# Transformer block with hybrid attention, gated branches and gated feed-forward layer

A Trainium2 kernel in Tile, and a series of changes to it. Each change is traced through the code, then its result is given.

The kernel runs one transformer block over 256 rows in two row tiles of 128. Each fp32 operand of a projection is split by ScalarE and VectorE into `hi` and `lo` F32R parts, and TensorE adds three products of them in PSUM; some column pairs use a seven-product block scheme (`project_pair`). Attention outputs collect in `o_raw`, whose words hold the raw transposed input `x_raw` at the start. Normalisation, transposes and attention are generators in two FIFO queues, `stages` and `slow_stages`, advanced from the weight loops, while `behind` attaches a step to a given weight split. Dependencies between instructions follow the order in which the code writes them, and `tc.keep_in_program_order` pins chosen instructions.

## The inputs

The reference program's inputs, by name, type and shape:

~~~text
x: float32 [1, 256, 2048]
g_mix: float32 [1, 2048]
w_in: float32 [1, 2048, 12288]
q_gain: float32 [1, 12, 128]
k_gain: float32 [1, 12, 128]
w_branch: float32 [1, 2048, 2048]
w_out: float32 [1, 2048, 2048]
g_ffn: float32 [1, 2048]
w_gu: float32 [1, 2048, 11264]
w_down: float32 [1, 5632, 2048]
rel_bias: float32 [32, 12]
~~~

## The kernel

This version passes the check below. Parts that the changes do not touch are left out, as marked.

~~~python
from contextlib import ExitStack
import numpy as np
import concourse.bass as bass
import concourse.tile as tile
from concourse import mybir
from concourse._compat import with_exitstack
F32 = mybir.dt.float32
F32R = mybir.dt.float32r
U16 = mybir.dt.uint16
AF = mybir.ActivationFunctionType
ALU = mybir.AluOpType
AX = mybir.AxisListType
PSUM = bass.MemoryType.PSUM
DRAM = bass.MemoryType.DRAM
P = 128
D = 2048
S = 256
NT = S // P
KT = D // P
HD = 128
H_A, H_B, H_C = 4, 6, 6
NH = H_A + H_B + H_C
H_SOFT = H_B + H_C
D_FF = 5632
NF = D_FF // P
NB = 512
EPS = 1e-6
SCALE = HD ** -0.5
N_BUCKETS = 32
MAX_DISTANCE = 2048
NEG = -1e30
NDIST = 3 * P
PAR_AT = (0, KT, 2 * KT, 2 * KT + H_SOFT, 2 * KT + 2 * H_SOFT)
NPAR = PAR_AT[-1]
def distance_tables():
# ... lines 36 to 46 left out
    extra = np.concatenate([np.tile(causal, (H_B, 1)), np.tile(dilated, (H_C, 1))])
    return onehot, extra.astype(np.float32)
@with_exitstack
def hybrid_block(ctx: ExitStack, tc: tile.TileContext, x, rel_bias, w_in, w_branch, w_out, w_gu, w_down, xT, gains,
# ... lines 51 to 54 left out
    consts = ctx.enter_context(tc.tile_pool(name="consts", bufs=1))
    small = ctx.enter_context(tc.tile_pool(name="small", bufs=2))
    acc = ctx.enter_context(tc.tile_pool(name="acc", bufs=2, space=PSUM))
    tr = ctx.enter_context(tc.tile_pool(name="tr", bufs=2, space=PSUM))
    pat = ExitStack()
    att = pat.enter_context(tc.tile_pool(name="att", bufs=1, space=PSUM))
    dram = ctx.enter_context(tc.tile_pool(name="dram", bufs=1, space=DRAM))
    consts.tile([P, 344], F32, name="fill")
    par = consts.tile([P, NPAR], F32, name="par")
    nc.scalar.dma_start(par, gains)
    g1, g2, q_gain, k_gain = (par[:, a:b] for a, b in zip(PAR_AT, PAR_AT[1:]))
    ident = consts.tile([P, P], F32, name="ident")
# ... lines 67 to 69 left out
    def pool(stack, name, side, bufs=1):
        return stack.enter_context(tc.tile_pool(name=name, bufs=bufs, side=side, reuse_waits="tile"))
    h2_stack, ph1, pm, pgx = ExitStack(), ExitStack(), ExitStack(), ExitStack()
    LINE = 512
    pool(ctx, "rim", "right").tile([P, (LINE - 32) // 4], F32, name="rim")
    wpool = pool(ctx, "wpool", "right", 5)
    scratch = pool(ctx, "scratch", "right", 12)
    gx = pool(pgx, "gx", "right", 2)
    def half_kb(dt=F32):
        return scratch.tile([P, NB], dt, name="sc")
    turn = ["ps", "qs"]
    def banks():
        turn.reverse()
        return [acc.tile([P, NB], F32, name=turn[1]) for _ in range(2)]
    def fetch(dst, src):
        tc.keep_in_program_order(nc.sync.dma_start(dst, src))
    def split(hi, lo, src, pin=False):
        for op in nc.scalar.copy(hi, src), nc.vector.tensor_sub(lo, src, hi.bitcast(F32)):
            if pin:
                tc.keep_in_program_order(op)
    def raw_weights(w, row0, c, col0):
        raw = wpool.tile([P, 2, NB], F32, name="w_raw", bufs=4)
        src = w[row0 + c * P: row0 + (c + 2) * P, col0: col0 + NB].rearrange("(k p) n -> p k n", p=P)
        return raw, nc.sync.dma_start(raw, src)
    split_count = [0]
    at_split = {}
    def after_split():
        split_count[0] += 1
        for step in at_split.pop(split_count[0], ()):
            step()
    def behind(n, step, *args):
        at_split.setdefault(n, []).append(lambda: step(*args))
    def weights(w, row0, k0, nk, col0):
        for c in range(k0, nk, 2):
            raw = raw_weights(w, row0, c, col0)[0]
            hi = wpool.tile([P, 2, NB], F32R, name="w_hi")
            lo = wpool.tile([P, 2, NB], F32R, name="w_lo")
            split(hi, lo, raw)
            after_split()
            for k in range(2):
                yield c + k, hi[:, k, :], lo[:, k, :]
    stages, slow_stages = [], []
    def advance(queue):
        while queue:
            try:
                next(queue[0])
                return
            except StopIteration:
                queue.pop(0)
    def finish_stages(queue):
        while queue:
            advance(queue)
    def project(acts, k0, w, row0, nk, col0, ps=None, done=0, last=1):
        ps = ps or banks()
        held = []
        for k, w_hi, w_lo in weights(w, row0, done, nk, col0):
            if k:
                advance(stages)
            if k % 2 == 0 and k:
                advance(slow_stages)
            held.append((k, w_hi, w_lo))
            if k < nk - last or k == nk - 1:
                for t in range(NT):
                    for kk, hi, lo in held:
                        product(ps[t], *acts.plain(t, k0 + kk), hi, lo, kk == 0, kk == nk - 1)
                held = []
        return ps
    def by_turns(ps, w):
        return ps.rearrange("p (j l) -> p j l", l=2), w.rearrange("p (l j) -> p j l", l=2)
    def product(ps, ah, al, wh, wl, start=False, stop=False):
        how = dict(skip_group_check=True)
        (ps, wh), (_, wl) = by_turns(ps, wh), by_turns(ps, wl)
        nc.tensor.matmul(ps, ah, wh, start=start, stop=False, **how)
        nc.tensor.matmul(ps, ah, wl, start=False, stop=False, **how)
        nc.tensor.matmul(ps, al, wh, start=False, stop=stop, **how)
    def rsqrt_mean(dst, ss, n, cols, engine=nc.vector):
        v = small.tile([P, cols], F32, name=f"rs_v{cols}")
        engine.tensor_scalar(v, ss, 1.0 / n, EPS, op0=ALU.mult, op1=ALU.add)
        y = small.tile([P, cols], F32, name=f"rs_y{cols}")
        nc.scalar.activation(y, v, AF.Ln)
        nc.scalar.activation(y, y, AF.Exp, scale=-0.5)
        t = small.tile([P, cols], F32, name=f"rs_t{cols}")
        for it in range(2):
            engine.tensor_mul(t, y, y)
            engine.tensor_mul(t, t, v)
            engine.tensor_scalar(t, t, -0.5, 1.5, op0=ALU.mult, op1=ALU.add)
            engine.tensor_mul(dst if it else y, y, t)
    def transpose4(src):
        pt = tr.tile([P, 4, P], F32, name="tr")
        for i in range(4):
            nc.tensor.transpose(pt[:, i, :], src[:, i * P:(i + 1) * P], ident)
        return pt
    class Columns:
        def __init__(self, pl, name, nk):
            self.hi, self.lo = (pl.tile([P, nk, S], F32R, name=f"{name}_{n}") for n in ("hi", "lo"))
        def put(self, c, t, src, pin=False):
            k, q = slice(4 * c, 4 * c + 4), slice(t * P, (t + 1) * P)
            split(self.hi[:, k, q], self.lo[:, k, q], src, pin)
        def plain(self, t, k):
            return self.hi[:, k, t * P:(t + 1) * P], self.lo[:, k, t * P:(t + 1) * P]
    def sums(t0, t1, pin=False):
        a11, a12, a21, a22 = (a[:, 2 * kh:2 * kh + 2, :] for a in (t0, t1) for kh in range(2))
        first = nc.vector.tensor_sub(a22, a21, a22)
        if pin:
            tc.keep_in_program_order(first)
        nc.vector.tensor_sub(a21, a11, a21)
        nc.vector.tensor_sub(a11, a22, a11)
        nc.vector.tensor_add(a12, a12, a11)
    SUM_AT = {3: (1, 0), 5: (1, 1), 6: (0, 0), 7: (0, 1)}
    class Sums:
        def __init__(self, pl, name, wc, alloc=True):
            self.wc, self.name, self.s = wc, name, {}
            if alloc:
                for c in wc:
                    self.place(pl, c)
        def place(self, pl, c):
            self.s[c] = [pl.tile([P, 4, S], F32R, name=f"{self.name}_s{n}{c}") for n in ("hi", "lo")]
        def put_sums(self, c, t0, t1, whole=None):
            sums(t0, t1)
            if whole is not None:
                split(*self.s[c], whole)
            else:
                for t, a in enumerate((t0, t1)):
                    split(*[x[:, :, t * P:(t + 1) * P] for x in self.s[c]], a)
        def form(self, f, c, j):
            if f in SUM_AT:
                kh, t = SUM_AT[f]
                return [x[:, 2 * kh + j, t * P:(t + 1) * P] for x in self.s[c]]
            return self.plain(*{1: (0, 4 * c + j), 2: (0, 4 * c + 2 + j), 4: (1, 4 * c + 2 + j)}[f])
    class Chunks(Sums):
        def __init__(self, pl, name, n, wc, alloc=True):
            super().__init__(pl, name, wc, False)
            self.t = {}
            if alloc:
                for c in range(n):
                    self.place(pl, c)
        def place(self, pl, c):
            if c in self.wc:
                super().place(pl, c)
                self.t[c] = [[pl.tile(sh, F32R, name=f"{self.name}_{t}{n}{c}") for n in ("hi", "lo")]
                             for t, sh in enumerate(([P, 4, P], [P, 2, P]))]
            else:
                self.t[c] = [pl.tile([P, 4, S], F32R, name=f"{self.name}_{n}{c}") for n in ("hi", "lo")]
        def put(self, c, t, src, pin=False):
            if c in self.wc:
                split(*self.t[c][t], src[:, 2:4] if t else src, pin)
            else:
                split(*[x[:, :, t * P:(t + 1) * P] for x in self.t[c]], src, pin)
        def plain(self, t, k):
            c, i = k // 4, k % 4
            if c in self.wc:
                return [x[:, i - 2 if t else i] for x in self.t[c][t]]
            return [x[:, i, t * P:(t + 1) * P] for x in self.t[c]]
    class Both(Sums):
        def __init__(self, pl, cols, wc):
            super().__init__(pl, "b", wc)
            self.plain = cols.plain
    WC = (0, 1)
    def load(w, k, col0, pl=None, pin=False):
        raw = pl.tile([P, 2, NB], F32, name="g_raw", bufs=6 if pl is gx else 4) if pl else wpool.tile([P, 2, NB], F32, name="w_raw", bufs=4)
        (nc.sync.dma_start if w is w_down and not pin else fetch)(raw, w[k * P:(k + 2) * P, col0:col0 + NB].rearrange("(k p) n -> p k n", p=P))
        return raw
    def parts(src):
        hi = wpool.tile([P, 2, NB], F32R, name="w_hi")
        lo = wpool.tile([P, 2, NB], F32R, name="w_lo")
        split(hi, lo, src)
        advance(stages)
        in_pairs[0] += 1
        if in_pairs[0] % 2:
            advance(slow_stages)
        after_split()
        return hi, lo
    in_pairs = [0]
    def snapshot(ps):
        sb = half_kb()
        nc.scalar.copy(sb, ps)
        return sb
    def add_into(dsts, srcs):
        for d, a in zip(dsts, srcs):
            tc.keep_in_program_order(nc.vector.tensor_add(d, d, a))
    def quarter(acts, w, kh, col0):
        return [load(w, 4 * c + 2 * kh, col0, gx) for c in acts.wc]
    def begin_pair(acts, w, colA, colB, seed=False):
        b11, b12 = (quarter(acts, w, 0, col0) for col0 in (colA, colB))
        p11 = [parts(b) for b in b11]
        u = [gx.tile([P, 2, NB], F32, name="u") for _ in acts.wc]
        for a, b, d in zip(b11, b12, u):
            nc.vector.tensor_add(d, a, b)
        if w is w_in:
            for c, b in zip(acts.wc, b12):
                rows = w[(4 * c + 2) * P:(4 * c + 4) * P, colB:colB + NB].rearrange("(k p) n -> p k n", p=P)
                tc.keep_in_program_order(nc.gpsimd.dma_start(b, rows, accum_op=ALU.add))
        b21 = quarter(acts, w, 1, colA)
        return p11, b12, u, b21, [parts(b) for b in (u if seed else b21)], seed
    def project_pair(acts, w, colA, colB, begun=None, nxt=None):
        cols = (colA, colB)
        X, Y = banks()
        Z, V = others()
        def form(ps, f, srcs, start, stop, split=False):
            for i, c in enumerate(acts.wc):
                wh, wl = srcs[i] if split else parts(srcs[i])
                for j in range(2):
                    product(ps, *acts.form(f, c, j), wh[:, j], wl[:, j], start and i + j == 0,
                            stop and i + j == len(acts.wc))
        def rest(n, k, p0, p1, start=False, stop=False, raw=None):
            wh, wl = parts(raw or load(w, k, cols[n]))
            for t, ps in ((1, p1), (0, p0)):
                for j in range(2):
                    product(ps, *acts.plain(t, k + j), wh[:, j], wl[:, j], bool(start and t == 1 and j == 0), stop and j == 1)
# ... lines 279 to 286 left out
        else:
# ... lines 288 to 290 left out
            z5 = snapshot(Z)
        first = [load(w, k, cols[1]) for k in ks[:2]]
        b22 = quarter(acts, w, 1, colB)
        rest(1, ks[0], Z, V, start=not seed, raw=first[0])
        rest(1, ks[1], Z, V, raw=first[1])
        add_into(u, b22)
        form(X, 6, u, False, True)
        x2 = snapshot(X)
        rest(1, ks[2], Z, V)
        if w is not w_in:
            add_into(b12, b22)
        form(X, 7, b12, False, True)
        x3 = snapshot(X)
        rest(1, ks[3], Z, V, stop=True)
        if seed:
            nc.vector.tensor_sub(x3, V, x3)
            c22 = x3
        else:
            nc.vector.tensor_sub(z5, z5, x3)
            c22 = half_kb()
            nc.vector.tensor_add(c22, V, z5)
        form(Z, 3, b22, False, True)
# ... lines 313 to 326 left out
    def idle(n):
        nothing = tr.tile([P, NB], F32, name="tr")
        ones = nc.const_aps.tensor(1.0, [P, NB], mybir.dt.bfloat16)
        for _ in range(n):
            tc.keep_in_program_order(nc.tensor.matmul(nothing, ones[:, :P], ones, start=True, stop=True))
    x1 = dram.tile([NT, P, D], F32, name="x1")
    p1 = pool(ph1, "p1", "left")
    o_raw = p1.tile([P, NH, S], F32, name="o_raw")
    h = Columns(p1, "h", KT)
    hs = Both(p1, h, WC)
    pa = pool(pat, "pa", "left", 2)
    def load_x(c, queue):
        xc = [half_kb() for _ in range(NT)]
        for t in range(NT):
            queue(xc[t], x[t * P:(t + 1) * P, c * NB:(c + 1) * NB])
        return xc
    def squares(xc, dst, c):
        for t in range(NT):
            nc.scalar.activation(half_kb(), xc[t], AF.Square, accum_out=dst[:, t, c:c + 1])
    ss1 = small.tile([P, NT, 4], F32, name="ss1", bufs=1)
    rstd = small.tile([P, NT], F32, name="rstd", bufs=1)
    gq = consts.tile([P, H_SOFT], F32, name="gq")
    V0 = 2 * NH * HD
    G0 = 3 * NH * HD + D + NB
    ONE_BY_ONE, BOTH = 4, 8
    x_raw = o_raw
    def fetch_x(k, n):
        fetch(x_raw[:, k:k + n, :], xT[:, k:k + n, :])
    def pairs_of_rows(k, col):
        return w_in[k * P:(k + 2) * P, col:col + NB].rearrange("(k p) n -> p k n", p=P)
    RAW = {(k, col): wpool.tile([P, 2, NB], F32, name="w_raw", bufs=4) for k in range(0, ONE_BY_ONE, 2) for col in (V0, G0)}
# ... lines 358 to 367 left out
    def x_high(k):
        nc.scalar.activation(h.hi[:, k, :], x_raw[:, k, :], AF.Copy, scale=g1[:, k:k + 1])
    def x_low(k):
        return nc.vector.scalar_tensor_tensor(h.lo[:, k, :], x_raw[:, k, :], g1[:, k:k + 1], h.hi[:, k, :].bitcast(F32),
                                       op0=ALU.mult, op1=ALU.subtract)
    first_banks = {V0: banks(), G0: banks()}
    how = dict(skip_group_check=True, stop=False)
    def first_products(col, k, hi, lo):
        for n, w in ((0, hi), (1, hi), (0, lo)):
            for t in range(NT):
                out, cols = by_turns(first_banks[col][t], w[:, k % 2])
                nc.tensor.matmul(out, h.plain(t, k)[n], cols, start=k + n == 0 and w is hi, **how)
    with tc.manual_schedule(engines={mybir.EngineType.PE, mybir.EngineType.DVE, mybir.EngineType.Activation}):
        for k in range(ONE_BY_ONE):
            if k % 2 == 0:
                words = {col: [wpool.tile([P, 2, NB], F32R, name=n) for n in ("w_hi", "w_lo")] for col in (V0, G0)}
# ... lines 384 to 395 left out
    def rest_of_x():
        for k in range(BOTH, KT):
            x_high(k)
            tc.keep_in_program_order(x_low(k))
            if k % 2 == 0:
                rows.append(load_x(len(rows), fetch))
            if k in (12, 13, 15):
                squares(rows[(12, 13, 15).index(k)], ss1, (12, 13, 15).index(k))
            yield
    def first_norm():
        for c in range(3, 4):
            squares(rows[c], ss1, c)
            yield
        sst = small.tile([P, NT], F32, name="sst", bufs=1)
        nc.vector.tensor_reduce(sst, ss1, op=ALU.add, axis=AX.X)
        rsqrt_mean(rstd, sst, D, NT, nc.gpsimd)
        yield
    rest = [rest_of_x()]
    for k in range(ONE_BY_ONE, BOTH, 2):
        for n in range(2):
            x_high(k + n)
            x_low(k + n)
        for col in (V0, G0):
            raw = wpool.tile([P, 2, NB], F32, name="w_raw", bufs=4)
            fetch(raw, pairs_of_rows(k, col))
            hi, lo = (wpool.tile([P, 2, NB], F32R, name=n) for n in ("w_hi", "w_lo"))
            split(hi, lo, raw)
            after_split()
            for n in range(2):
                first_products(col, k + n, hi, lo)
            if k + 2 == BOTH or 0:
                for _ in range(1):
                    advance(rest)
        if k == ONE_BY_ONE:
            for n in (BOTH, BOTH + 4):
                fetch_x(n, 4)
    def sums_of_h():
        yield
        yield
        for c in WC:
            chunk = x_raw[:, 4 * c:4 * c + 4, :]
            tc.keep_in_program_order(nc.vector.tensor_mul(chunk, chunk, g1[:, 4 * c:4 * c + 4, None].to_broadcast([P, 4, S])))
            yield
            sums(*(chunk[:, :, t * P:(t + 1) * P] for t in range(NT)), True)
            yield
            split(*hs.s[c], chunk)
            yield
    stages.extend((*rest, first_norm()))
    slow_stages.append(sums_of_h())
    def keep_before(blk, fill=0.0):
        nc.gpsimd.affine_select(out=blk, in_=blk, compare_op=ALU.is_gt, fill=fill, base=0,
                                pattern=[[0, 2], [1, P]], channel_multiplier=-1)
    signs = half_kb()
    nc.gpsimd.memset(signs[:, :2 * P], -1.0)
    nc.gpsimd.affine_select(out=signs[:, :P], in_=signs[:, :P], compare_op=ALU.is_gt, fill=0.0, base=0,
                            pattern=[[-1, P]], channel_multiplier=1)
    neg = pa.tile([P, 2 * P], F32R, name="neg", bufs=1)
    nc.scalar.copy(neg, signs[:, :2 * P])
    neg_after, neg_ones = neg[:, :P], neg[:, P:]
    vec = dram.tile([H_SOFT, NDIST], F32, name="vec")
    def parameters():
# ... lines 457 to 466 left out
        pb = tr.tile([P, 4 * P], F32, name="tr")
# ... lines 468 to 475 left out
    stages.append(parameters())
    def backwards(a):
        return a[..., ::-1]
    W0, W1 = 2 * S, 2 * P
    def diag_blocks(a):
        return (a[:, 0:W0].rearrange("p (h q) -> p h q", h=2)[:, :, 0:P],
                a[:, W0:W0 + W1].rearrange("p (h q) -> p h q", h=2))
    def finish(h0, po):
        nc.scalar.copy(o_raw[:, h0:h0 + 2, :], po)
    def stick_breaking(hl, qT, kT, v):
        z = att.tile([P, 2 * NB], F32, name="att")
# ... lines 487 to 492 left out
        l = pa.tile([P, n], F32, name="p", bufs=1)
# ... lines 494 to 496 left out
        sp = pa.tile([P, n], F32, name="pT", bufs=1)
        sp_hi = pa.tile([P, n], F32R, name="sp_hi", bufs=1)
        lo = half_kb(F32R), pa.tile([P, W1], F32R, name="sp_lo", bufs=1)
# ... lines 500 to 512 left out
        c = att.tile([P, 2 * NB], F32, name="att")
# ... lines 514 to 523 left out
        po = tr.tile([P, 2, S], F32, name="tr")
# ... lines 525 to 530 left out
    def softmax_pair(h0, hl, qT, kT, v, bias):
        s = att.tile([P, 2 * NB], F32, name="att")
# ... lines 533 to 538 left out
        p = pa.tile([P, n], F32, name="p", bufs=1)
# ... lines 540 to 543 left out
        st = pa.tile([P, 3, 4], F32, name="sm_st")
# ... lines 545 to 556 left out
        pT2 = pa.tile([P, 6 * P], F32, name="pT", bufs=1)
        pTs = [pT2[:, :3 * P], pT2[:, 3 * P:]]
        for i in range(2):
            pt = tr.tile([P, 4 * P], F32, name="tr")
# ... lines 561 to 567 left out
        po = tr.tile([P, 2, S], F32, name="tr")
        for i in range(2):
            cols = slice((hl + i) * HD, (hl + i + 1) * HD)
            nc.tensor.matmul(po[:, i, :], v[:, 0, cols], pTs[i][:, 0:S], start=True, stop=False)
            nc.tensor.matmul(po[:, i, P:S], v[:, 1, cols], pTs[i][:, S:3 * P], start=False, stop=True)
        finish(h0, po)
    def turn_out(src, room):
        halves = room[:, NB:].bitcast(U16).rearrange("p (b n) -> p b n", b=2)
        tc.keep_in_program_order(nc.scalar.copy(halves, src.bitcast(U16).rearrange("p (n b) -> p b n", b=2)))
        turned = room[:, :NB].bitcast(U16).rearrange("p (k q) -> p k q", k=8)
        tc.keep_in_program_order(nc.scalar.dma_start_transpose(turned, halves.rearrange("p b n -> p (b n)")))
    def turn_in(room):
        words = room[:, NB:]
        turned = room[:, :NB].bitcast(U16).rearrange("p (b k q) -> p b k q", b=2, k=4)
        tc.keep_in_program_order(nc.scalar.copy(words.bitcast(U16).rearrange("p (k q b) -> p b k q", b=2, k=4), turned))
        return words.rearrange("p (k q) -> p k q", k=4)
    joined = []
    def rows_to_columns(g, sbs, dst):
        if g:
            ss = pa.tile([P, 4 * NT * 2], F32, name="ss", bufs=1)
            for i, sb in enumerate(sbs):
                junk = half_kb()
                for hd in range(4):
                    cols = slice(hd * HD, (hd + 1) * HD)
                    nc.scalar.activation(
                        junk[:, cols], sb[:, cols], AF.Square, accum_out=ss[:, 4 * i + hd:4 * i + hd + 1])
                yield
            rr = pa.tile([P, 4 * NT * 2], F32, name="rr", bufs=1)
            rsqrt_mean(rr, ss, HD, 4 * NT * 2)
            yield
        for i, sb in enumerate(sbs):
            if g:
                sb3 = sb.rearrange("p (h d) -> p h d", h=4)
                nc.vector.tensor_mul(sb3, sb3, rr[:, 4 * i:4 * i + 4, None].to_broadcast([P, 4, HD]))
                for _ in range(3):
                    yield
            j, t = divmod(i, NT)
            pt = transpose4(sb)
            d = dst[j][:, :, t * P:(t + 1) * P]
            if j == 0 and g:
                hs = 4 * g - H_A
                nc.vector.tensor_mul(d, backwards(pt), gq[:, hs:hs + 4, None].to_broadcast([P, 4, P]))
            else:
                nc.scalar.copy(d, pt)
            joined.append(j)
        yield
    def until_joined(g):
        while len(joined) < 4 * (g + 1):
            yield
    def attention(g, qT, kT, v):
        biases = []
        if g:
            for hl in (0, 2):
                bias = pa.tile([P, 2, S], F32, name="bias")
# ... lines 622 to 630 left out
    gate_mem = dram.tile([3, 4, NT, P, NB], F32, name="gate_mem")
    def opened(gt, src, t):
        return nc.scalar.activation(gt, src, AF.Sigmoid, scale=rstd[:, t:t + 1])
    def keep_gate(c, b, srcs):
        for t in reversed(range(NT)):
            gt = kept[c, b][t] if (c, b) in kept else half_kb()
            if (c, b) in unopened:
                nc.scalar.copy(gt, srcs[t])
            else:
                opened(gt, srcs[t], t)
            if (c, b) not in kept:
                nc.gpsimd.dma_start(gate_mem[b, c, t], gt)
    heads = {}
    def keep_v(g, ps):
        heads["v", g] = v = pa.tile([P, NT, NB], F32, name="v")
        def scaled():
            for t in range(NT):
                nc.scalar.activation(v[:, t, :], ps[t], AF.Copy, scale=rstd[:, t:t + 1])
            yield
        if g:
            finish_stages([scaled()])
        else:
            stages.append(scaled())
    def attend(g):
        slow_stages.append(until_joined(g))
        slow_stages.append(attention(g, *heads["qk", g], heads["v", g]))
        slow_stages.append(mark(g))
    done = []
    def mark(g):
        done.append(g)
        return
        yield
    def finish_heads(g):
        while g not in done:
            advance(slow_stages)
    def keep_qk(g, q0, q1, k0, k1):
        sbs = []
        if not g:
            q_scale = small.tile([P, NT], F32, name="sst", bufs=1)
# ... lines 670 to 674 left out
        heads["qk", g] = qkT = [pa.tile([P, 4, S], F32, name=f"{n}T") for n in "qk"]
        if g:
            stages.append(rows_to_columns(g, sbs, qkT))
        else:
            slow_stages.append(rows_to_columns(g, sbs, qkT))
            slow_stages.append(attention(g, *qkT, heads["v", g]))
            slow_stages.append(mark(g))
    chunks = [(c, b) for c in range(4) for b in range(3)]
    chunks = chunks[4:] + chunks[:4]
    unopened = chunks[:2]
    rooms = [o_raw[:, k:k + 4, :].rearrange("p k q -> p (k q)") for k in range(0, NH, 4)]
    def keep_in(rooms, first, second):
        kept[first], kept[second] = ([room[:, n:n + NB] for room in rooms] for n in (0, NB))
    kept = {}
    keep_in(rooms[:2], (0, 0), (0, 1))
    units = [("v", 0), ("gate", chunks[0]), ("qk", 0), ("qk", 1), ("vv", (1, 2)), ("qk", 2), ("qk", 3),
             ("vg", (3, chunks[1]))]
    units += [("gates", chunks[i:i + 2]) for i in range(2, len(chunks), 2)]
    def gate_col(c, b):
        return 3 * NH * HD + b * D + c * NB
    def pair_of(kind, what):
        if kind == "qk":
            return hs, w_in, what * NB, NH * HD + what * NB
        if kind == "gates":
            return hs, w_in, gate_col(*what[0]), gate_col(*what[1])
        if kind == "vv":
            return hs, w_in, V0 + what[0] * NB, V0 + what[1] * NB
        if kind == "vg":
            return hs, w_in, V0 + what[0] * NB, gate_col(*what[1])
    def in_turn():
        turn.reverse()
        return [acc.tile([P, NB], F32, name=turn[1]) for _ in range(2)]
    def beside():
        return [acc2.tile([P, NB], F32, name=n) for n in "zv"]
    def split_o(k):
        split(o.hi[:, k:k + 4, :], o.lo[:, k:k + 4, :], o_raw[:, k:k + 4, :], True)
    others = in_turn
    ahead = None
    for (kind, what), after in zip(units, units[1:] + [(None, None)]):
        if kind == "gates" and what[0] == chunks[6]:
            finish_stages(slow_stages)
            pat.close()
            acc2 = ctx.enter_context(tc.tile_pool(name="acc2", bufs=1, space=PSUM))
# ... lines 718 to 720 left out
            rooms[2:2] = [turned.tile([P, 2 * NB], F32, name="room") for _ in range(NT)]
# ... lines 722 to 753 left out
        elif kind == "gate":
            keep_gate(*what, ps)
        else:
            keep_gate(*what[1], ps[2:])
            keep_gate(*what[0], ps[:2])
    pgx.close()
    m = Columns(pool(pm, "pm", "right"), "m", KT)
    LAST_H = 2
    def to_m(c, srcs, rooms, out_at, in_at):
        n = split_count[0]
        for t in range(NT):
            behind(n + out_at[t], turn_out, srcs[t], rooms[t])
            behind(n + in_at[t], lambda t: m.put(c, t, turn_in(rooms[t]), True), t)
    def take_gate(gt, src):
        gt.append(half_kb())
        fetch(gt[-1], src)
    behind(split_count[0] + 1, split_o, 8)
    behind(split_count[0] + 3, split_o, 12)
    ahead_gates = {}
    for c in range(4):
        turning = [rooms[(NT * c + t) % len(rooms)] for t in range(NT)]
        ms = [room[:, :NB] for room in turning]
        for b, (k0, nk) in enumerate(((0, H_A), (H_A, H_B), (H_A + H_B, H_C))):
            gt = ahead_gates.pop((c, b), None) or list(kept.get((c, b), ()))
            for t in range(NT):
                if (c, b) in unopened:
                    behind(split_count[0] + 1 + t, lambda t, gt: tc.keep_in_program_order(opened(gt[t], gt[t], t)), t, gt)
                elif not gt:
                    behind(split_count[0] + 1 + t, take_gate, gt, gate_mem[b, c, t])
            if (c, b + 1) in unopened:
                ahead_gates[c, b + 1] = []
                for t in range(NT):
                    behind(split_count[0] + 1 + t, take_gate, ahead_gates[c, b + 1], gate_mem[b + 1, c, t])
            ps = project(o, k0, w_branch, k0 * P, nk, c * NB)
            for t in range(NT):
                if b == 0:
                    nc.vector.tensor_mul(ms[t], ps[t], gt[t])
                else:
                    nc.vector.tensor_mul(gt[t], ps[t], gt[t])
                    nc.vector.tensor_add(ms[t], ms[t], gt[t])
        if c == unopened[-1][0]:
            tc.keep_in_program_order(nc.scalar.preload_act_table_set("natural_log_exp_and_others"))
        to_m(c, ms, turning, *(((4, 7), (10, 12)) if c < 3 else ((4, 5), (6, 6))))
    def out_of_rows(src, rooms, pl, name, bufs):
        rooms.append(pl.tile([P, 2, NB], F32, name=name, bufs=bufs).rearrange("p k n -> p (k n)"))
        turn_out(src, rooms[-1])
    def into_h(c, t, rooms):
        words = turn_in(rooms[t])
        nc.vector.tensor_mul(words, words, g2[:, 4 * c:4 * c + 4, None].to_broadcast([P, 4, P]))
        h2.put(c, t, words)
    def next_h(c, xc):
        n, rooms = split_count[0], []
        out_at, in_at = ((4, 8), (11, 14)) if c < 1 else ((4, 7), (9, 11))
        for t in range(NT):
            behind(n + out_at[t], lambda t: out_of_rows(xc[t], rooms, gx, "g_raw", 6), t)
            behind(n + in_at[t], into_h, c, t, rooms)
        if c in WC:
            behind(n + in_at[1] + 1, lambda: h2.put_sums(c, *[r[:, NB:].rearrange("p (k q) -> p k q", k=4) for r in rooms]))
    def next_h_now(c, xc):
        for _ in range(4 - c):
            yield
        for t in range(NT):
            pt = transpose4(xc[t])
            hs = half_kb().rearrange("p (k q) -> p k q", k=4)
            nc.vector.tensor_mul(hs, pt, g2[:, 4 * c:4 * c + 4, None].to_broadcast([P, 4, P]))
            h2.put(c, t, hs)
            yield
    ss2 = small.tile([P, NT, 4], F32, name="ss2", bufs=1)
    def keep_x1(c, ps, xc):
        for t in range(NT):
            nc.vector.tensor_add(xc[t], ps[t], xc[t])
            behind(split_count[0] + (6, 9)[t], lambda t: tc.keep_in_program_order(
                nc.scalar.dma_start(x1[t, :, c * NB:(c + 1) * NB], xc[t])), t)
        squares(xc, ss2, c)
        if c < LAST_H:
            next_h(c, xc)
        else:
            stages.append(next_h_now(c, xc))
    for c in range(4):
        xc = [half_kb() for _ in range(NT)]
        for t in range(NT):
            behind(split_count[0] + (1, 2)[t], lambda t: fetch(xc[t], x[t * P:(t + 1) * P, c * NB:(c + 1) * NB]), t)
        ps = project(m, 0, w_out, 0, KT, c * NB)
        if c == 0:
            ph1.close()
            pe = pool(ctx, "pe", "left")
            WD = (4, 6, 8)
            ORDER = [0, 1, 2, 4, 3, 6, 5, 8, 7, 9, 10]
            EARLY = 3
            a = Chunks(None, "a", NF // 4, WD, False)
            for e in ORDER[:EARLY]:
                a.place(pe, e)
            h2 = Chunks(pool(h2_stack, "h2p", "left"), "h", KT // 4, WC)
            gx = pool(h2_stack, "gx2", "left", 2)
        if c == 3:
            ahead = begin_pair(h2, w_gu, 0, D_FF)
        keep_x1(c, ps, xc)
    pm.close()
    pr = pool(ctx, "pr", "right")
    gd = pool(ctx, "gd", "right", 4)
    rstd2 = small.tile([P, NT], F32, name="rstd2", bufs=1)
    def second_norm():
        sst2 = small.tile([P, NT], F32, name="sst2", bufs=1)
        nc.vector.tensor_reduce(sst2, ss2, op=ALU.add, axis=AX.X)
        rsqrt_mean(rstd2, sst2, D, NT, nc.gpsimd)
        for _ in range(8):
            yield
        tc.keep_in_program_order(nc.scalar.preload_act_table_set("silu_and_others"))
        yield
    stages.append(second_norm())
    a_mem = dram.tile([NF // 4, P, 4, S], F32, name="a_mem")
    PAIR = 22
    def into_a(c, t, rooms):
        words = turn_in(rooms[t])
        if c < EARLY:
            behind(split_count[0] + (7, 10)[t], a.put, c, t, words, True)
        else:
            tc.keep_in_program_order(nc.scalar.dma_start(a_mem[c, :, :, t * P:(t + 1) * P], words))
    def to_a(c, srcs, out_at, in_at, room):
        n, rooms = split_count[0], []
        for t in range(NT):
            behind(n + out_at[t], lambda t: out_of_rows(srcs[t], rooms, *room(t)), t)
            behind(n + in_at[t], into_a, c, t, rooms)
# ... lines 877 to 891 left out
    def fetch_a(c):
        raw = pr.tile([P, 2, NB], F32, name="a_raw", bufs=2).rearrange("p k (j q) -> p (k j) q", j=2)
        nc.sync.dma_start(raw, a_mem[c])
        return raw
    def take_a(pl, c, raw):
        a.place(pl, c)
        if c in WD:
            t0, t1 = (raw[:, :, t * P:(t + 1) * P] for t in range(NT))
            a.put(c, 0, t0, True)
            a.put(c, 1, t1, True)
            a.put_sums(c, t0, t1, raw)
        else:
            split(*a.t[c], raw, True)
    h2_stack.close()
    pd = pool(ctx, "pd", "left")
    def take_rest():
        cs = ORDER[EARLY:-1]
        raws = [fetch_a(c) for c in cs[:2]]
        for i, (c, steps) in enumerate(zip(cs, (4, 6, 5, 6, 6, 6, 7, 7))):
            for _ in range(steps):
                yield
            take_a(pd, c, raws.pop(0))
            if i + 2 < len(cs):
                raws.append(fetch_a(cs[i + 2]))
    stages.append(take_rest())
    def more_sums(cs, rooms):
        raws = []
        for c in cs:
            raws.append(pr.tile([P, 2, NB], F32, name="a_raw", bufs=2).rearrange("p k (j q) -> p (k j) q", j=2))
            nc.gpsimd.dma_start(raws[-1], a_mem[c])
        yield
        for c, raw, e in zip(cs, raws, rooms):
            a.s[c] = [pe.tile([P, 4, S], F32R, name=f"a_{n}{e}") for n in ("hi", "lo")]
            a.put_sums(c, *(raw[:, :, t * P:(t + 1) * P] for t in range(NT)), raw)
            yield
    def down_pair(c0, mine, spare, queues, more=(), pace=(6, 1)):
# ... lines 928 to 931 left out
        begun = set()
        xc = {}
        def take_x1():
            for t in range(NT):
                for n in range(2):
                    xc[t, n] = half_kb()
                    fetch(xc[t, n], x1[t, :, c0 + n * NB:c0 + (n + 1) * NB])
                    yield
        x1_back = take_x1()
        def into(ps, lhs, wh, wl, last=False):
            for j in range(2):
                product(ps, *lhs(j), wh[:, j], wl[:, j], id(ps) not in begun, last and j == 1)
                begun.add(id(ps))
        def rest(c, n, kh, last=False):
            k = 4 * c + 2 * kh
            wh, wl = parts(load(w_down, k, c0 + n * NB))
            for t in range(NT):
                into(own[t, n], lambda j: a.plain(t, k + j), wh, wl, last)
        def form(ps, f, c, src, last=False):
            wh, wl = parts(src)
            into(ps, lambda j: a.form(f, c, j), wh, wl, last)
        def seven(c, f1, f5, f6, f7, last):
            def quarter(kh, n, pin=False):
                return load(w_down, 4 * c + 2 * kh, c0 + n * NB, gd, pin and c0 == 0 and c == by_seven[0])
            b11 = quarter(0, 0)
# ... lines 957 to 959 left out
            u = gd.tile([P, 2, NB], F32, name="u", bufs=1)
# ... lines 961 to 992 left out
        def by_sevens():
            f = spare()
            for c in by_seven:
                yield from seven(c, *f, c == by_seven[-1])
            yield from combine(*f)
        sevens = by_sevens()
        plain = [(c, n, kh) for c in ORDER if c not in by_seven for kh in range(2) for n in range(2)]
        for i, at in enumerate(plain[:-4]):
            rest(*at)
            if i >= 4 * len(more):
                next(with_sums, None)
            if i >= 10:
                next(x1_back, None)
            if i >= pace[0]:
                for _ in range(pace[1]):
                    next(sevens, None)
        for _ in sevens:
            pass
# ... lines 1011 to 1021 left out
    def in_acc():
        return banks() + banks()
    def elsewhere():
        return [acc2.tile([P, NB], F32, name=n) for n in "zv"] + [tr.tile([P, NB], F32, name="tr") for _ in range(2)]
    down_pair(0, in_acc, elsewhere, (nc.scalar, nc.gpsimd))
    down_pair(2 * NB, elsewhere, in_acc, (nc.scalar, nc.sync), (5, 7), (3, 2))
_INS = ["x", "rel_bias"]
_WEIGHTS = ["w_in", "w_branch", "w_out", "w_gu", "w_down"]
def kernel(**inputs):
# ... lines 1031 to 1043 left out
    for name, a in given.items():
        arrays[f"in_{name}"] = a
        args.append(nc.dram_tensor(f"in_{name}", a.shape, mybir.dt.from_np(a.dtype), kind="ExternalInput").ap())
    args.append(nc.dram_tensor("out_0", (1, S, D), F32, kind="ExternalOutput").ap())
# ... lines 1048 to 1052 left out
~~~

## The check

Each version is built for the chip and then run in the instruction-level simulator with its race detector on. The run must end, and the outputs must be finite and agree with the reference within bounds. A version can fail by a data race (a PSUM bank conflict among them), a semaphore race, a deadlock, NaN or inf, wrong values, a read of memory that it has not written, or a refusal by the build. The simulator fills memory that was never written with NaN and refuses most reads of bytes that still belong to an earlier tile. Tile gives a tile its slot at its first write; tiles of one tag take their slots in the order in which the code first writes them, while other ready work may be reordered; a deadlock over slots is found when the kernel is built.

## Change 1, to the kernel above

~~~diff
--- before.py
+++ after.py
@@ -631,21 +631,30 @@
     gate_mem = dram.tile([3, 4, NT, P, NB], F32, name="gate_mem")
     def opened(gt, src, t):
         return nc.scalar.activation(gt, src, AF.Sigmoid, scale=rstd[:, t:t + 1])
-    def keep_gate(c, b, srcs):
+    def keep_gate(c, b, srcs, late=(None, None)):
         for t in reversed(range(NT)):
             gt = kept[c, b][t] if (c, b) in kept else half_kb()
-            if (c, b) in unopened:
-                nc.scalar.copy(gt, srcs[t])
+            def keep(t, gt):
+                if (c, b) in unopened:
+                    op = nc.scalar.copy(gt, srcs[t])
+                else:
+                    op = opened(gt, srcs[t], t)
+                if late[t] is not None:
+                    tc.keep_in_program_order(op)
+                if (c, b) not in kept:
+                    nc.gpsimd.dma_start(gate_mem[b, c, t], gt)
+            if late[t] is None:
+                keep(t, gt)
             else:
-                opened(gt, srcs[t], t)
-            if (c, b) not in kept:
-                nc.gpsimd.dma_start(gate_mem[b, c, t], gt)
+                behind(split_count[0] + late[t], keep, t, gt)
     heads = {}
     def keep_v(g, ps):
         heads["v", g] = v = pa.tile([P, NT, NB], F32, name="v")
         def scaled():
+            while not in_pairs[0]:
+                yield
             for t in range(NT):
-                nc.scalar.activation(v[:, t, :], ps[t], AF.Copy, scale=rstd[:, t:t + 1])
+                tc.keep_in_program_order(nc.scalar.activation(v[:, t, :], ps[t], AF.Copy, scale=rstd[:, t:t + 1]))
             yield
         if g:
             finish_stages([scaled()])
~~~

The change lets `keep_gate` postpone its copies through an optional `late`, makes the `scaled` stage of `keep_v` wait until `in_pairs[0]` is nonzero, and pins its activations in program order. Two things are to be checked: whether `scaled` is emitted before the first product that reuses the bank holding `ps` of `("v", 0)`, and whether `keep_gate` under its default `late` issues the same operations as before.

`first_banks = {V0: banks(), G0: banks()}` gives `("v", 0)` both `ps` slots and the gate both `qs` slots of `acc`, so `X, Y = banks()` of the first pair reuses `ps`. Its first factors come from `p11 = [parts(b) for b in b11]`, two calls, and `begin_pair` makes two more without a product. Each `parts` runs `advance(stages)` before `in_pairs[0] += 1`, so the count is 0 in the first call and 1 in the second. The new `while` discards turns only until then. A `scaled` at the head of the queue is emitted in the second call, ahead of the pair's products; one still behind `parameters()` keeps the turn it had. For later `g`, `finish_stages([scaled()])` follows a pair, so the loop ends.

The calls `keep_gate(*what, ps)`, `keep_gate(*what[1], ps[2:])` and `keep_gate(*what[0], ps[:2])` pass no `late`. `keep(t, gt)` then runs at once, makes the same choice between copy and `opened`, skips the pin and starts the same store. `t` and `gt` are arguments, so operations and order are unchanged.

Verdict: it passes the check.

Result: the version passed the check.

## Change 2, to the kernel above

~~~diff
--- before.py
+++ after.py
@@ -576,12 +576,15 @@
         tc.keep_in_program_order(nc.scalar.copy(halves, src.bitcast(U16).rearrange("p (n b) -> p b n", b=2)))
         turned = room[:, :NB].bitcast(U16).rearrange("p (k q) -> p k q", k=8)
         tc.keep_in_program_order(nc.scalar.dma_start_transpose(turned, halves.rearrange("p b n -> p (b n)")))
-    def turn_in(room):
-        words = room[:, NB:]
+    def turn_in(room, words=None):
+        if words is None:
+            words = room[:, NB:].rearrange("p (k q) -> p k q", k=4)
         turned = room[:, :NB].bitcast(U16).rearrange("p (b k q) -> p b k q", b=2, k=4)
-        tc.keep_in_program_order(nc.scalar.copy(words.bitcast(U16).rearrange("p (k q b) -> p b k q", b=2, k=4), turned))
-        return words.rearrange("p (k q) -> p k q", k=4)
+        tc.keep_in_program_order(nc.scalar.copy(words.bitcast(U16).rearrange("p k (q b) -> p b k q", b=2), turned))
+        return words
     joined = []
+    BY_DMA = (1, 2)
+    rooms = [o_raw[:, k:k + 4, :].rearrange("p k q -> p (k q)") for k in range(0, NH, 4)]
     def rows_to_columns(g, sbs, dst):
         if g:
             ss = pa.tile([P, 4 * NT * 2], F32, name="ss", bufs=1)
@@ -595,21 +598,50 @@
             rr = pa.tile([P, 4 * NT * 2], F32, name="rr", bufs=1)
             rsqrt_mean(rr, ss, HD, 4 * NT * 2)
             yield
-        for i, sb in enumerate(sbs):
-            if g:
-                sb3 = sb.rearrange("p (h d) -> p h d", h=4)
-                nc.vector.tensor_mul(sb3, sb3, rr[:, 4 * i:4 * i + 4, None].to_broadcast([P, 4, HD]))
-                for _ in range(3):
+        def scaled(i):
+            sb3 = sbs[i].rearrange("p (h d) -> p h d", h=4)
+            nc.vector.tensor_mul(sb3, sb3, rr[:, 4 * i:4 * i + 4, None].to_broadcast([P, 4, HD]))
+        def place(i):
+            j, t = divmod(i, NT)
+            return j, dst[j][:, :, t * P:(t + 1) * P]
+        def out_of(i):
+            scaled(i)
+            turn_out(sbs[i], rooms[2 + i % NT])
+        def into(i):
+            j, d = place(i)
+            if j:
+                turn_in(rooms[2 + i % NT], d)
+            else:
+                hs = 4 * g - H_A
+                nc.vector.tensor_mul(d, backwards(turn_in(rooms[2 + i % NT])), gq[:, hs:hs + 4, None].to_broadcast([P, 4, P]))
+            joined.append(j)
+        if g in BY_DMA:
+            for i in range(NT):
+                out_of(i)
+                yield
+            for i in range(NT):
+                for _ in range(5 if i == 0 else 1):
                     yield
-            j, t = divmod(i, NT)
-            pt = transpose4(sb)
-            d = dst[j][:, :, t * P:(t + 1) * P]
-            if j == 0 and g:
-                hs = 4 * g - H_A
-                nc.vector.tensor_mul(d, backwards(pt), gq[:, hs:hs + 4, None].to_broadcast([P, 4, P]))
-            else:
-                nc.scalar.copy(d, pt)
-            joined.append(j)
+                into(i)
+                out_of(NT + i)
+            for i in range(NT):
+                for _ in range(5 if i == 0 else 1):
+                    yield
+                into(NT + i)
+        else:
+            for i, sb in enumerate(sbs):
+                j, d = place(i)
+                if g:
+                    scaled(i)
+                    for _ in range(3):
+                        yield
+                pt = transpose4(sb)
+                if g and not j:
+                    hs = 4 * g - H_A
+                    nc.vector.tensor_mul(d, backwards(pt), gq[:, hs:hs + 4, None].to_broadcast([P, 4, P]))
+                else:
+                    nc.scalar.copy(d, pt)
+                joined.append(j)
         yield
     def until_joined(g):
         while len(joined) < 4 * (g + 1):
@@ -682,7 +714,6 @@
     chunks = [(c, b) for c in range(4) for b in range(3)]
     chunks = chunks[4:] + chunks[:4]
     unopened = chunks[:2]
-    rooms = [o_raw[:, k:k + 4, :].rearrange("p k q -> p (k q)") for k in range(0, NH, 4)]
     def keep_in(rooms, first, second):
         kept[first], kept[second] = ([room[:, n:n + NB] for room in rooms] for n in (0, NB))
     kept = {}
~~~

The change turns the query and key rows of groups 1 and 2 into columns by DMA transposes through `rooms[2]` and `rooms[3]`, not by `transpose4`. Two things are to be checked: whether those parts of `o_raw` hold no live `x_raw` rows or `finish` outputs while `rows_to_columns` uses them, and whether `turn_in` reassembles every word correctly into the strided slice given as `words`.

`rooms[2]` and `rooms[3]` are heads 8 to 15 of `o_raw`, the words of `x_raw` rows 8 to 15. Those rows are read in `rest_of_x`, which precedes both groups in the FIFO `stages`; `sums_of_h` touches rows 0 to 7. Groups 0 and 1 finish into heads 0 to 7. In `attend`, group 2's attention follows `until_joined(2)`, which needs 12 entries of `joined`, and the twelfth is appended after group 2's last `turn_in`. Group 3 still uses `transpose4`. `out_of(NT + i)` reuses a room after `into(i)`. Nothing live is overwritten.

`turn_out` puts 512 low halves before 512 high halves. Transposing eight 128-column blocks leaves, at partition i, block (b, k), position q, half b of source word [q, 128k + i]. `turn_in` writes it into half b of `words[i, k, q]`, because `p k (q b)` keeps `b` innermost within each contiguous run of 128 words. The bitcast never crosses a run, so the stride of 256 words between heads in `d` leaves every word whole.

Verdict: it passes the check.

Result: the version passed the check.

## Change 3, to the kernel above

~~~diff
--- before.py
+++ after.py
@@ -119,20 +119,15 @@
     def finish_stages(queue):
         while queue:
             advance(queue)
-    def project(acts, k0, w, row0, nk, col0, ps=None, done=0, last=1):
+    def project(acts, k0, w, row0, nk, col0, ps=None, done=0, upto=None):
         ps = ps or banks()
-        held = []
-        for k, w_hi, w_lo in weights(w, row0, done, nk, col0):
+        for k, w_hi, w_lo in weights(w, row0, done, upto or nk, col0):
             if k:
                 advance(stages)
             if k % 2 == 0 and k:
                 advance(slow_stages)
-            held.append((k, w_hi, w_lo))
-            if k < nk - last or k == nk - 1:
-                for t in range(NT):
-                    for kk, hi, lo in held:
-                        product(ps[t], *acts.plain(t, k0 + kk), hi, lo, kk == 0, kk == nk - 1)
-                held = []
+            for t in range(NT):
+                product(ps[t], *acts.plain(t, k0 + k), w_hi, w_lo, k == 0, k == nk - 1)
         return ps
     def by_turns(ps, w):
         return ps.rearrange("p (j l) -> p j l", l=2), w.rearrange("p (l j) -> p j l", l=2)
@@ -167,14 +162,15 @@
             split(self.hi[:, k, q], self.lo[:, k, q], src, pin)
         def plain(self, t, k):
             return self.hi[:, k, t * P:(t + 1) * P], self.lo[:, k, t * P:(t + 1) * P]
-    def sums(t0, t1, pin=False):
+    def sum_steps(t0, t1):
         a11, a12, a21, a22 = (a[:, 2 * kh:2 * kh + 2, :] for a in (t0, t1) for kh in range(2))
-        first = nc.vector.tensor_sub(a22, a21, a22)
-        if pin:
-            tc.keep_in_program_order(first)
-        nc.vector.tensor_sub(a21, a11, a21)
-        nc.vector.tensor_sub(a11, a22, a11)
-        nc.vector.tensor_add(a12, a12, a11)
+        yield nc.vector.tensor_sub(a22, a21, a22)
+        yield nc.vector.tensor_sub(a21, a11, a21)
+        yield nc.vector.tensor_sub(a11, a22, a11)
+        yield nc.vector.tensor_add(a12, a12, a11)
+    def sums(t0, t1):
+        for _ in sum_steps(t0, t1):
+            pass
     SUM_AT = {3: (1, 0), 5: (1, 1), 6: (0, 0), 7: (0, 1)}
     class Sums:
         def __init__(self, pl, name, wc, alloc=True):
@@ -249,13 +245,15 @@
             tc.keep_in_program_order(nc.vector.tensor_add(d, d, a))
     def quarter(acts, w, kh, col0):
         return [load(w, 4 * c + 2 * kh, col0, gx) for c in acts.wc]
+    def by_dma(w, colA):
+        return w is w_in or (w is w_gu and colA == 0)
     def begin_pair(acts, w, colA, colB, seed=False):
         b11, b12 = (quarter(acts, w, 0, col0) for col0 in (colA, colB))
         p11 = [parts(b) for b in b11]
         u = [gx.tile([P, 2, NB], F32, name="u") for _ in acts.wc]
         for a, b, d in zip(b11, b12, u):
             nc.vector.tensor_add(d, a, b)
-        if w is w_in:
+        if by_dma(w, colA):
             for c, b in zip(acts.wc, b12):
                 rows = w[(4 * c + 2) * P:(4 * c + 4) * P, colB:colB + NB].rearrange("(k p) n -> p k n", p=P)
                 tc.keep_in_program_order(nc.gpsimd.dma_start(b, rows, accum_op=ALU.add))
@@ -297,7 +295,7 @@
         form(X, 6, u, False, True)
         x2 = snapshot(X)
         rest(1, ks[2], Z, V)
-        if w is not w_in:
+        if not by_dma(w, colA):
             add_into(b12, b22)
         form(X, 7, b12, False, True)
         x3 = snapshot(X)
@@ -410,7 +408,30 @@
         nc.vector.tensor_reduce(sst, ss1, op=ALU.add, axis=AX.X)
         rsqrt_mean(rstd, sst, D, NT, nc.gpsimd)
         yield
+    def sums_of_h():
+        chunks = [x_raw[:, 4 * c:4 * c + 4, :] for c in WC]
+        def gain(c):
+            tc.keep_in_program_order(nc.vector.tensor_mul(chunks[c], chunks[c],
+                                                          g1[:, 4 * c:4 * c + 4, None].to_broadcast([P, 4, S])))
+            return sum_steps(*(chunks[c][:, :, t * P:(t + 1) * P] for t in range(NT)))
+        def put(n):
+            split(*hs.s[WC[n]], chunks[n], True)
+        for op in gain(0):
+            tc.keep_in_program_order(op)
+        for _ in range(4):
+            yield
+        steps = gain(1)
+        yield
+        put(0)
+        yield
+        for n, op in enumerate(steps):
+            tc.keep_in_program_order(op)
+            if n % 2:
+                yield
+        put(1)
+        yield
     rest = [rest_of_x()]
+    slow_stages.append(sums_of_h())
     for k in range(ONE_BY_ONE, BOTH, 2):
         for n in range(2):
             x_high(k + n)
@@ -423,25 +444,14 @@
             after_split()
             for n in range(2):
                 first_products(col, k + n, hi, lo)
-            if k + 2 == BOTH or 0:
-                for _ in range(1):
-                    advance(rest)
+            if k + 2 == BOTH:
+                advance(rest)
+            if (k, col) != (ONE_BY_ONE, V0):
+                advance(slow_stages)
         if k == ONE_BY_ONE:
             for n in (BOTH, BOTH + 4):
                 fetch_x(n, 4)
-    def sums_of_h():
-        yield
-        yield
-        for c in WC:
-            chunk = x_raw[:, 4 * c:4 * c + 4, :]
-            tc.keep_in_program_order(nc.vector.tensor_mul(chunk, chunk, g1[:, 4 * c:4 * c + 4, None].to_broadcast([P, 4, S])))
-            yield
-            sums(*(chunk[:, :, t * P:(t + 1) * P] for t in range(NT)), True)
-            yield
-            split(*hs.s[c], chunk)
-            yield
     stages.extend((*rest, first_norm()))
-    slow_stages.append(sums_of_h())
     def keep_before(blk, fill=0.0):
         nc.gpsimd.affine_select(out=blk, in_=blk, compare_op=ALU.is_gt, fill=fill, base=0,
                                 pattern=[[0, 2], [1, P]], channel_multiplier=-1)
@@ -589,9 +599,10 @@
                 junk = half_kb()
                 for hd in range(4):
                     cols = slice(hd * HD, (hd + 1) * HD)
-                    nc.scalar.activation(
-                        junk[:, cols], sb[:, cols], AF.Square, accum_out=ss[:, 4 * i + hd:4 * i + hd + 1])
-                yield
+                    tc.keep_in_program_order(nc.scalar.activation(
+                        junk[:, cols], sb[:, cols], AF.Square, accum_out=ss[:, 4 * i + hd:4 * i + hd + 1]))
+                    if hd % 2:
+                        yield
             rr = pa.tile([P, 4 * NT * 2], F32, name="rr", bufs=1)
             rsqrt_mean(rr, ss, HD, 4 * NT * 2)
             yield
~~~

The change drops the held products in `project`, starts `sums_of_h` earlier in pinned steps, spreads the squares in `rows_to_columns`, and adds to `b12` by DMA for the first `w_gu` pair. Two things are to be checked: whether `gain` overwrites each `x_raw` chunk only after its last read by `x_high` and `x_low`, and whether that pair's `b12` receives the rows of `b22` exactly once.

In the loop over `k` 4 and 6, `advance(slow_stages)` first runs at `(4, G0)`. `gain(0)` then overwrites `x_raw` rows 0 to 3, which belong to the earlier block `for k in range(ONE_BY_ONE)`. The loop gives three turns in all, at `(4, G0)`, `(6, V0)` and `(6, G0)`, which leaves the generator at the third of its four bare yields. `gain(1)` needs the fifth turn, after the loop, when `x_high` and `x_low` of rows 4 to 7 are written. Both multiplications thus follow the last reads of their rows, and the tracked accesses to `o_raw` make VectorE wait for ScalarE.

`b12` is loaded from `colB` and read into `u`. For `w_gu` with `colA` 0, `by_dma` is true, and the GpSimd DMA adds rows `(4 * c + 2) * P` to `(4 * c + 4) * P`, the rows of `b22`. The Trainium skill, "DMA: Bandwidth & Descriptors", ties accumulation to GpSimd. `project_pair` tests `if not by_dma(w, colA)`, so it skips `add_into(b12, b22)` exactly there. The rows enter once, before form 7 splits `b12`.

Verdict: it passes the check.

Result: the version passed the check.

## Change 4, on top of change 2

~~~diff
--- before.py
+++ after.py
@@ -631,16 +631,7 @@
         else:
             for i, sb in enumerate(sbs):
                 j, d = place(i)
-                if g:
-                    scaled(i)
-                    for _ in range(3):
-                        yield
-                pt = transpose4(sb)
-                if g and not j:
-                    hs = 4 * g - H_A
-                    nc.vector.tensor_mul(d, backwards(pt), gq[:, hs:hs + 4, None].to_broadcast([P, 4, P]))
-                else:
-                    nc.scalar.copy(d, pt)
+                nc.scalar.copy(d, transpose4(sb))
                 joined.append(j)
         yield
     def until_joined(g):
~~~

The change reduces the `else` branch of `rows_to_columns` to a plain transpose and copy, without `scaled`, its yields, `backwards` or `gq`. Two things are to be checked: whether every group that takes this branch needs neither the `rr` scaling nor the reversed, `gq`-weighted queries, and whether the loop without yields still lets the `tr` and scratch slots be released in written order.

`units` holds `("qk", 0)` to `("qk", 3)` and `BY_DMA = (1, 2)`, so the `else` branch serves groups 0 and 3. For group 0 the `if g` lines did nothing in the version it starts from. For group 3, `ss` and `rr` are still computed, but `scaled(i)`, which alone multiplies by `rr`, is no longer called. The query and key rows of heads 12 to 15 keep their raw size.

The queries of group 3 also lose `backwards` and the gains `gq[:, hs:hs + 4]`, with `hs` = 4 * 3 - 4 = 8. Groups 1 and 2 still receive both in `into`, and group 3 has the same kind of heads: `H_SOFT` covers heads 4 to 15. Its scores therefore come from unnormalised queries in the wrong order. The values are finite, and heads 12 to 15 feed the third branch of `w_branch` and so the output.

Each `transpose4` takes one of two `tr` slots and its copy follows at once, so the slot is released in written order. The loop without yields blocks nothing; the dropped arithmetic spoils the result.

Verdict: it gives wrong values.

Result: the version gave wrong values.

~~~text
output 0 (1, 256, 2048): relative error 8.618e-01 (under 2e-2 is asked for); farthest at (0, 129, 1091): 38.373905181884766 for -16.508569717407227
~~~

## Change 5, on top of change 3

~~~diff
--- before.py
+++ after.py
@@ -253,7 +253,7 @@
         u = [gx.tile([P, 2, NB], F32, name="u") for _ in acts.wc]
         for a, b, d in zip(b11, b12, u):
             nc.vector.tensor_add(d, a, b)
-        if by_dma(w, colA):
+        if w is w_in:
             for c, b in zip(acts.wc, b12):
                 rows = w[(4 * c + 2) * P:(4 * c + 4) * P, colB:colB + NB].rearrange("(k p) n -> p k n", p=P)
                 tc.keep_in_program_order(nc.gpsimd.dma_start(b, rows, accum_op=ALU.add))
@@ -804,7 +804,7 @@
                     nc.vector.tensor_add(ms[t], ms[t], gt[t])
         if c == unopened[-1][0]:
             tc.keep_in_program_order(nc.scalar.preload_act_table_set("natural_log_exp_and_others"))
-        to_m(c, ms, turning, *(((4, 7), (10, 12)) if c < 3 else ((4, 5), (6, 6))))
+        to_m(c, ms, turning, *(((4, 7), (10, 12)) if c < 3 else ((4, 5), (8, 8))))
     def out_of_rows(src, rooms, pl, name, bufs):
         rooms.append(pl.tile([P, 2, NB], F32, name=name, bufs=bufs).rearrange("p k n -> p (k n)"))
         turn_out(src, rooms[-1])
@@ -844,7 +844,14 @@
         xc = [half_kb() for _ in range(NT)]
         for t in range(NT):
             behind(split_count[0] + (1, 2)[t], lambda t: fetch(xc[t], x[t * P:(t + 1) * P, c * NB:(c + 1) * NB]), t)
-        ps = project(m, 0, w_out, 0, KT, c * NB)
+        if c == 0:
+            ps = project(m, 0, w_out, 0, KT, 0, upto=12)
+            second = project(m, 0, w_out, 0, KT, NB, upto=4)
+            project(m, 0, w_out, 0, KT, 0, ps, 12)
+        elif c == 1:
+            ps = project(m, 0, w_out, 0, KT, NB, second, 4)
+        else:
+            ps = project(m, 0, w_out, 0, KT, c * NB)
         if c == 0:
             ph1.close()
             pe = pool(ctx, "pe", "left")
~~~

The change makes the accumulating DMA in `begin_pair` conditional on `w is w_in`, and interleaves the first two `w_out` projections, with the last `m` chunk put two splits later. Two things are to be checked: whether `b12` gains `b22` exactly once before form 7 in every pair, and whether `m.put` for chunk 3 precedes the first product that reads `m` from `k` 12 on.

`ahead = begin_pair(h2, w_gu, 0, D_FF)` loads `b12` from the upper half of each chunk's rows at `colB`. The accumulating DMA now stands under `if w is w_in:`, which is false for `w_gu`, so `b22` is not added there. The other place that adds it, `add_into(b12, b22)`, stands under `if not by_dma(w, colA):`, and `by_dma` is still true for `w is w_gu and colA == 0`. For this one pair both are skipped. The `w_in` pairs still add by DMA, and `w_gu` pairs with another `colA` add on VectorE.

`form(X, 7, b12, False, True)` therefore multiplies its sums by `b12` alone for both chunks of `WC`. `x3 = snapshot(X)` carries the error through `z5` into `c22`, the second row tile of the `D_FF` columns. Those wrong finite values pass on to `w_down`.

`m.put` of chunk 3 is in time. The projections up to 12 and up to 4 make 6 + 2 splits, both puts run at the eighth, and `k` 12 comes at the ninth.

Verdict: it gives wrong values.

Result: the version gave wrong values.

~~~text
output 0 (1, 256, 2048): relative error 2.478e-01 (under 2e-2 is asked for); farthest at (0, 184, 1224): -30.318979263305664 for -6.089545249938965
~~~

## Change 6, on top of change 3

~~~diff
--- before.py
+++ after.py
@@ -804,7 +804,7 @@
                     nc.vector.tensor_add(ms[t], ms[t], gt[t])
         if c == unopened[-1][0]:
             tc.keep_in_program_order(nc.scalar.preload_act_table_set("natural_log_exp_and_others"))
-        to_m(c, ms, turning, *(((4, 7), (10, 12)) if c < 3 else ((4, 5), (6, 6))))
+        to_m(c, ms, turning, *(((4, 7), (10, 12)) if c < 3 else ((4, 5), (8, 8))))
     def out_of_rows(src, rooms, pl, name, bufs):
         rooms.append(pl.tile([P, 2, NB], F32, name=name, bufs=bufs).rearrange("p k n -> p (k n)"))
         turn_out(src, rooms[-1])
@@ -844,7 +844,14 @@
         xc = [half_kb() for _ in range(NT)]
         for t in range(NT):
             behind(split_count[0] + (1, 2)[t], lambda t: fetch(xc[t], x[t * P:(t + 1) * P, c * NB:(c + 1) * NB]), t)
-        ps = project(m, 0, w_out, 0, KT, c * NB)
+        if c == 0:
+            ps = project(m, 0, w_out, 0, KT, 0, upto=12)
+            second = project(m, 0, w_out, 0, KT, NB, upto=4)
+            project(m, 0, w_out, 0, KT, 0, ps, 12)
+        elif c == 1:
+            ps = project(m, 0, w_out, 0, KT, NB, second, 4)
+        else:
+            ps = project(m, 0, w_out, 0, KT, c * NB)
         if c == 0:
             ph1.close()
             pe = pool(ctx, "pe", "left")
~~~

The change runs the first `w_out` projection to `k` 12, begins the second for four `k`, then finishes both, and puts the last `m` chunk at split 8 instead of 6. Two things are to be checked: whether `m.put` for chunk 3 comes before any product that reads those columns, and whether `ps` and `second` each accumulate every `k` once in banks of their own.

`to_m(3, ...)` takes `n = split_count[0]` and sets both `m.put` calls at n + 8. `weights` splits two `k` at a time, so `upto=12` makes splits n + 1 to n + 6 and `upto=4` makes n + 7 and n + 8. `after_split()` precedes the `yield`, so the puts are written before the products of that split. `k` 12, the first to read chunk 3, comes with split n + 9. Chunk 2 was queued eight splits earlier at 10 and 12, which is n + 2 and n + 4; `k` 8 comes at n + 5. Every column is written before it is read.

`banks()` alternates two tags with two one-bank slots each, so `ps` and `second` hold four different banks. `ps` takes `k` 0 to 11 and then 12 to 15; `second` takes 0 to 3 and then 4 to 15. `start` is set at `k` 0 only and `stop` at 15. The Trainium skill, "PSUM — Partial Sum Buffer", confines a starting matmul's clear to its own bank, so `second` leaves the open sums of `ps` intact.

Verdict: it passes the check.

Result: the version passed the check.

## Change 7, to the kernel above

~~~diff
--- before.py
+++ after.py
@@ -911,8 +911,12 @@
             for _ in range(steps):
                 yield
             take_a(pd, c, raws.pop(0))
-            if i + 2 < len(cs):
+            if i + 2 < len(cs) - 1:
                 raws.append(fetch_a(cs[i + 2]))
+            elif i + 2 == len(cs):
+                for _ in range(0):
+                    yield
+                raws.append(fetch_a(cs[-1]))
     stages.append(take_rest())
     def more_sums(cs, rooms):
         raws = []
@@ -935,7 +939,7 @@
             for t in range(NT):
                 for n in range(2):
                     xc[t, n] = half_kb()
-                    fetch(xc[t, n], x1[t, :, c0 + n * NB:c0 + (n + 1) * NB])
+                    nc.sync.dma_start(xc[t, n], x1[t, :, c0 + n * NB:c0 + (n + 1) * NB])
                     yield
         x1_back = take_x1()
         def into(ps, lhs, wh, wl, last=False):
@@ -1001,7 +1005,7 @@
             rest(*at)
             if i >= 4 * len(more):
                 next(with_sums, None)
-            if i >= 10:
+            if i >= 4 * (2 - len(more) // 2) + 2:
                 next(x1_back, None)
             if i >= pace[0]:
                 for _ in range(pace[1]):
~~~

The change issues the last `fetch_a` of `take_rest` one chunk later, unpins the `x1` loads in `take_x1`, and starts them sooner in the second `down_pair`. Two things are to be checked: whether `raws` still supplies each chunk of `cs` once, before its `take_a`, and whether the earlier, unpinned loads into `xc` leave enough scratch slots for the other `half_kb` tiles to proceed.

`cs = ORDER[EARLY:-1]` has seven chunks, and `raws` starts with `cs[0]` and `cs[1]`. Passes 0 to 3 each pop one and append `cs[2]` to `cs[5]`. Pass 4 pops `cs[4]` and appends nothing, since 6 is neither below 6 nor equal to 7. Pass 5 pops `cs[5]` and fetches `cs[6]`; pass 6 pops that. `range(0)` adds no yield, so each `take_a` keeps its turn, and each chunk arrives once.

Scratch has 12 slots and `take_x1` holds four. In the first `down_pair` the start is still 4 * 2 + 2 = 10, and with `pace` (6, 1) step 5 of `sevens` meets one `xc` tile and step 8 all four. In the second, the start is 6 and `pace` is (3, 2): six steps come first, steps 7 and 8 meet one tile, and the fourth arrives before step 13. At equal steps the second pair holds no more slots than the first. Without the pin, slots still go in written order, and the tracked writes of `x1` precede the loads.

Verdict: it passes the check.

Result: the version passed the check.
